# A change to a kernel

A Trainium2 kernel in raw Bass. Each change is traced through the code before it is run; then its result is given, and at the end why.

## The inputs

From the reference program:

~~~python
D_MODEL = 1024
BATCH = 1
SEQ = 256
DEPTH = 2
GRID_W = 64
CTX_LEN = 256
HEAD_DIM = 64
A_HEADS = 8
A_KV_HEADS = 2
B_HEADS = 8
NB_KH_MAX = 8
NB_KW = 16
C_HEADS = 16
C_KV_HEADS = 2
C_WINDOW = 128
Q_BLOCK = 128
D_FF = 2816
CONV_W = 3
ROPE_THETA = 10000.0
LN_EPS = 1e-5
RMS_EPS = 1e-6
NEG = -1e30
DN_ALPHA = (2 * DEPTH) ** 0.25
DN_BETA = (8 * DEPTH) ** -0.25
N_EVEN = (DEPTH + 1) // 2
N_ODD = DEPTH // 2
A_Q = A_HEADS * HEAD_DIM
A_KV = A_KV_HEADS * HEAD_DIM
B_W = B_HEADS * HEAD_DIM
EVEN_IN = A_Q + 2 * A_KV + 3 * B_W
EVEN_MIX = A_Q + B_W
C_Q = C_HEADS * HEAD_DIM
C_KV = C_KV_HEADS * HEAD_DIM
ODD_IN = C_Q + 2 * C_KV
ODD_MIX = C_Q
EPS = 1e-6
CONV_CH = 512
CONV_WIDTH = 31
N_HEADS = 8
V_DIM = 2 * HEAD_DIM
QK_W = N_HEADS * 2 * HEAD_DIM
ATTN_W = N_HEADS * V_DIM
ROPE_BASE = 10000.0
POOL_CH = 512
POOL_WINDOWS = (2, 4, 8, 16)
POOL_GROUP = POOL_CH // len(POOL_WINDOWS)
N_BRANCH = 3
D_FF_2 = -(-(8 * D_MODEL) // (3 * 256)) * 256
N_MOD = 6
COL_A = 0
def setup_inputs(seed=0):
    out = dict(first_inputs(seed))
    for name, value in second_inputs(seed + 1).items():
        if name != "x":
            out[name + "_2"] = value
    return out
def setup_inputs(seed=0):
    import zlib
    import numpy as np
    out = dict(_drawn_inputs(seed))
    spreads = {}
    factors = {'ctx': 4.601,
     'ada_b': 5.574,
     'ev_q_gain': 8.0,
     'ev_k_gain': 8.0,
     'ev_rpb': 8.0,
     'od_sink': 8.0,
     'ffn_conv_b': 8.0,
     'g_pre_mix_2': 6.291,
     'g_post_mix_2': 6.661,
     'b_gate_2': 8.0,
     'conv_b_2': 8.0,
     'conv_ln_g_2': 8.0,
     'conv_ln_b_2': 8.0,
     'lam_q1_2': 8.0,
     'lam_k1_2': 8.0,
     'lam_q2_2': 3.695,
     'lam_k2_2': 4.314,
     'subln_g_2': 8.0,
     'g_pre_ffn_2': 5.025,
     'g_post_ffn_2': 7.005}
    for name, (base, spread) in spreads.items():
        noise = np.random.default_rng([zlib.crc32(name.encode()), seed]).standard_normal(out[name].shape)
        drawn = base * np.exp(spread * noise) if base else spread * noise
        out[name] = __import__('jax').numpy.asarray(drawn.astype(out[name].dtype))
    for name, factor in factors.items():
        out[name] = (out[name] * factor).astype(out[name].dtype)
    return out
~~~

## The kernel

This version passes the check below. Parts that the changes do not touch are left out, as marked.

~~~python
from contextlib import ExitStack
import math
import numpy as np
import concourse.bass as bass
from concourse import mybir
F32 = mybir.dt.float32
F32R = mybir.dt.float32r
ALU = mybir.AluOpType
ACT = mybir.ActivationFunctionType
AX_X = mybir.AxisListType.X
P = 128
D = 1024
KC = D // P
S = 256
TOK = 2 * S
TT = TOK // P
HD = 64
FF = 2816
FC = FF // P
GRID_W = 64
# ... lines 21 to 27 left out
POOL_PAD = 8
# ... lines 29 to 31 left out
RING = 4
# ... lines 33 to 35 left out
SLAB = 8
DOWN = [6, 5, 6, 5]
def columns(spec):
    at, out = 0, {}
# ... lines 40 to 44 left out
                   ("q_gain", 1), ("k_gain", 1), ("sink", 16)])
V2, NV2 = columns([("mod_b", 48), ("g_pre_mix", 8), ("g_post_mix", 8), ("g_pre_ffn", 8), ("g_post_ffn", 8),
# ... lines 47 to 54 stand in the diff
        self.name, self.groups, self.tiles, self.n, self.kind, self.halved = name, groups, tiles, n, kind, halved
        self.emptied = emptied if isinstance(emptied, tuple) else (emptied, emptied)
        self.per = len(tiles)
        self.step = 8 if name.startswith("branch") else RING if self.per == 1 else 2
    def tiles_of(self, g, j):
        return self.tiles[j]
    def halved_at(self, g):
        return self.halved
# ... lines 63 to 69 stand in the diff
        if l == 0:
            plan += [Linear("ev_qk", 13, [8], TOK, "scalar"), Linear("ev_v", 5, [8], TOK, "scalar")]
            modulation(1, 0, 1, 2)
            modulation(1, 1, 0, 1)
# ... lines 74 to 101 left out
    for i, L in enumerate(plan):
        L.next = plan[i + 1] if i + 1 < len(plan) else None
        L.slab0, L.half0 = slab, half
        L.empty0 = dict(emptied)
        L.before = dict(last)
# ... lines 107 to 114 left out
def build(nc, T):
    LIN, ORDER = plan_linears()
    ctx = ExitStack()
    with ctx:
        def sem(name):
            return ctx.enter_context(nc.semaphore(name))
        bank = [ctx.enter_context(nc.psum_tensor(f"bank{i}", [P, 512], F32)) for i in range(8)]
# ... lines 122 to 126 left out
        def view(name, at, words, dt=F32):
            return nc.alloc_sbuf_tensor_at(name, [P, words], dt, offset=at)
        def sb(name, words):
            return view(name, region(words), words)
        R_H, R_L = region(KC * TOK), region(KC * TOK)
        R_1, R_2, R_C = region(24 * TOK), region(24 * TOK), region(8 * TOK)
        R_W, R_WH = region(RING * SLAB * P), region(RING * SLAB * P)
        X_ = sb("x", KC * TOK)
        BIG = view("big", R_1, 24 * TOK)
        QK_ = view("qk", R_2, 16 * TOK)
# ... lines 137 to 139 left out
        SC_ = view("conv_space", R_C, 8 * TOK)
        TMP_ = sb("tmp", 2 * TOK)
        RS_ = sb("rstd", TOK)
        raw = view("ring", R_W, RING * SLAB * P)
        vec = sb("vec", 2 * NV)
# ... lines 145 to 151 stand in the diff
        smax = sb("smax", NS)
        ssum = sb("ssum", NS)
        srec = sb("srec", NS)
        ssink = sb("ssink", NS)
# ... lines 156 to 162 left out
        X, QK, G, SC = chunks(X_, KC), chunks(QK_, 16), chunks(BIG, 24), chunks(SC_, 8)
        HH, HL, FH, FL, OH = chunks(HH_, KC), chunks(HL_, KC), chunks(FH_, FC), chunks(FL_, FC), chunks(OHL, 16)
        HS, O = chunks(HF, KC), chunks(LF, KC)
# ... lines 166 to 182 left out
        MASKB = BIG[:, 22 * TOK:22 * TOK + 2 * S].rearrange("p (q t) -> p q t", q=2)
# ... lines 184 to 190 stand in the diff
        OUTB = [bank[7], bank[1]]
        def vcol(layer, at, n=1):
            return vec[:, bass.ds(at + NV * (layer % 2), n)]
        landed = [sem(f"slab_landed{i}") for i in range(RING)]
        slab_done = sem("slab_done")
# ... lines 196 to 202 stand in the diff
        half_ready = sem("scalar_streams_ready")
        h_ready = sem("both_halves_ready")
        rows_copied, mod_turned, mod_stored = sem("mod_rows_copied"), sem("mod_turned"), sem("mod_stored")
# ... lines 206 to 247 left out
        class At:
            def __init__(self, L, g, u, turn):
                self.L, self.g, self.u, self.turn = L, g, u, turn
            def over(self, k):
                return self.g // k if self.turn is None else self.turn * (self.L.step // k) + self.u // k
            def full(self):
                return self.g * self.L.per + (self.L.per + self.L.slab0)
            def emptied(self, back=0):
                L, who = self.L, self.L.emptied[self.u % 2]
                if L.emptied[0] == L.emptied[1]:
                    return emptied[who], self.g + (L.empty0[who] + 1 - back)
                return emptied[who], self.over(2) + (L.empty0[who] + 1 - back // 2)
            def slot(self, j):
                return (self.L.slab0 + self.u * self.L.per + j) % RING * SLAB * P
            def landed(self, j):
                L = self.L
                n = L.slab0 + (self.g if self.turn is None else self.u) * L.per + j
                use = n // RING + 1
                if self.turn is not None:
                    use = self.turn * (L.step * L.per // RING) + use
                s = landed[(L.slab0 + self.u * L.per + j) % RING]
                return s, use * 16
            def halved(self, j):
                L = self.L
                return self.g * L.per + (L.half0 + j + 1)
            def later(self, k):
                L = self.L
                j = k % L.per
                if self.turn is not None:
                    u = self.u + k // L.per
                    return At(L, self.turn * L.step + u, u, self.turn), j
                g = self.g + k // L.per
                if g < L.groups:
                    return At(L, g, g % L.step, None), j
                if L.next is None or L.next.kind == "rows":
                    return None
                k -= (L.groups - self.g) * L.per
                N = L.next
                return At(N, k // N.per, k // N.per, None), k % N.per
        def turns(eng, L, body, ahead=None):
# ... lines 288 to 308 left out
        def units_pair(qchunk, kchunk, chunk0, vcols, tiles, mask, sink, shared):
            out = []
            for c in range(8 if sink else 4):
                for half in range(2):
                    rows = slice(HD * half, HD * half + HD)
                    for qt in tiles:
# ... lines 315 to 320 left out
                        out.append(dict(
# ... lines 322 to 324 left out
                            rows=rows, out=O[rows, chunk0 + c, qt * P:(qt + 1) * P]))
            return out
        def units_diff(tiles):
            out = []
            for h in range(8):
                for qt in tiles:
# ... lines 331 to 334 left out
                    out.append(dict(subs=subs, T=keys.stop - keys.start, mask=None, diff=True, sink=None,
                                    v=[VT[:, k0 + t, h * P:(h + 1) * P] for t in range((keys.stop - keys.start) // P)],
                                    rows=slice(0, P), out=O[:, h, qt * P:(qt + 1) * P]))
            return out
        ATT = {
# ... lines 340 to 346 left out
        MODS = {"2_0_2": (1, TMP[:, 1, :]), "2_1_1": (1, TMP[:, 1, :])}
        for name in ("1_0_1", "1_1_0", "1_1_2"):
            MODS[name] = (0, SC[:, 7, :])
        for name in ("1_0_2", "1_1_1", "2_0_0"):
# ... lines 351 to 356 stand in the diff
            return bank[6 if MODS[name][0] == 1 else MODS[name][0]]
# ... lines 358 to 367 left out
        def _(sp):
            sp.dma_start(cvec[:, :], T["cvecs"]).then_inc(cvec_in, 16)
            for L in ORDER:
                w = T["w_" + L.name]
                def load(at):
                    for j in range(L.per):
                        n = at.g * L.per + (L.slab0 + j)
                        if not (isinstance(n, int) and n < RING):
                            sp.wait_ge(slab_done, n - (RING - 1))
# ... lines 377 to 384 left out
                        sp.dma_start(raw[:, at.slot(j):at.slot(j) + words], src[:, 0:words]).then_inc(at.landed(j)[0], 16)
                turns(sp, L, load)
            sp.wait_ge(x_ready, X_READS + 32)
            sp.dma_start(T["out"], X[:, :, 0:S]).then_inc(out_sem, 16)
            sp.wait_ge(out_sem, 16)
        @block.tensor
        def _(pe):
            n = Tally()
            def linear(name, rhs, waits=(), extra=None, arriving=None):
# ... lines 394 to 408 left out
                def tile(at, j, i, kc):
                    out = bank[at.u % 2][:, 0:L.n]
                    tiles = L.tiles_of(at.u, j)
                    cols = slice(at.slot(j) + i * P, at.slot(j) + (i + 1) * P)
                    first, last = kc == 0, j == L.per - 1 and i == tiles - 1
                    if L.halved_at(at.u):
                        high, low = rhs(kc, at)
                        pe.matmul(out, wh[:, cols], high, start=first, stop=False)
                        pe.matmul(out, wh[:, cols], low, start=False, stop=False)
                        ins = pe.matmul(out, wl[:, cols], high, start=False, stop=last)
                    else:
                        ins = pe.matmul(out, raw[:, cols], rhs(kc, at), start=first, stop=last)
                    if i == tiles - 1:
                        ins.then_inc(slab_done, 1)
                def arrived(kc):
                    pe.wait_ge(arriving[0], arriving[1] + kc + 1)
                def group(at):
# ... lines 426 to 439 left out
                    kc = 0
# ... lines 441 to 447 left out
                    if extra is not None:
                        extra(at.g)
                turns(pe, L, group)
            def mod_slab(name, k):
# ... lines 452 to 481 stand in the diff
                    pe.wait_ge(ready, n[ready])
                    ins = pe.matmul(bank[b][:, 0:width], ONES, src(c), start=(c == 0), stop=(c == chunks - 1))
                ins.then_inc(stat_done, 1)
            def rope(chunk, after):
# ... lines 486 to 489 left out
                pe.matmul(bank[2 + n["rope"] % 2][:, 0:S], ROT, chunk, start=True, stop=True).then_inc(rope_mm, 1)
# ... lines 491 to 508 left out
            def attend(name):
                units, beside = ATT[name], BESIDE[name]
                outs = OUTB[0:1] if units[0]["diff"] else OUTB
                pace = len(units) // (16 * len(beside))
# ... lines 513 to 515 left out
                def scores(u):
                    for i, (q, k) in enumerate(units[u]["subs"]):
# ... lines 518 to 520 left out
                        pe.matmul(SCORES[j % score_banks][:, 0:units[u]["T"]], q, k, start=True, stop=True).then_inc(sc_done, 1)
# ... lines 522 to 540 left out
                for u in range(len(units)):
                    if u + AHEAD < len(units):
# ... lines 543 to 558 stand in the diff
                n["sub"] += len(units) * spu
                n["unit"] += len(units)
# ... lines 561 to 568 left out
            def of_f(w):
                return lambda kc, at: (FH[:, kc, 0:w], FL[:, kc, 0:w])
            def stored():
                n["mod"] += 1
                pe.wait_ge(mod_stored, n["mod"])
# ... lines 574 to 580 stand in the diff
                    keep_busy(BUSY[w][0])
                stat(lambda c: HS[:, 0, 0:w], 1, w, presum, 2)
                if name:
                    mod_slab(name, 3)
                else:
                    keep_busy(BUSY[w][1])
# ... lines 587 to 602 stand in the diff
                            pe.wait_ge(hroot_ready, g - 1)
                        pe.matmul(bank[6 + g % 2][:, :], HEADS, QK[:, 8 + g, :], start=True, stop=True).then_inc(hsum_done, 1)
# ... lines 605 to 631 left out
                else:
                    layer_norm(w, "2_0_1")
            for l in range(2):
# ... lines 635 to 643 stand in the diff
                if l == 0:
                    mod_turn("2_0_1")
# ... lines 646 to 665 left out
                def head_sum(h):
                    pe.wait_ge(sub_sq, 8 * l + h + 1)
                    if h >= 2:
                        pe.wait_ge(root_ready, ROOTS + 13 * l + 2 + h - 1)
# ... lines 670 to 676 stand in the diff
                mod_turn(BESIDE[f"diff_{l}"][0])
                stored()
                linear(f"merge_{l}", lambda kc, at: (OH[:, kc, 0:w], OH[:, 8 + kc, 0:w]), arriving=coming())
# ... lines 680 to 691 left out
                stat(lambda c: QK[:, 8 + c, 0:w], KC, w, sq_ready, 3)
# ... lines 693 to 699 stand in the diff
                    stored()
# ... lines 701 to 710 left out
        def _(act):
            n = Tally()
            def ahead(what):
# ... lines 714 to 717 left out
                cols = slice(at.slot(j), at.slot(j) + at.L.tiles_of(at.u, j) * P)
                nc.scalar.copy(wh[:, cols], raw[:, cols]).then_inc(high_ready, 1)
            def products(name, body):
                turns(act, LIN[name], body, ahead)
            def copies(name, dst, scale=lambda g: False, after=None):
                L = LIN[name]
                def one(at):
                    act.wait_ge(slab_done, at.full())
# ... lines 726 to 736 left out
            def values_by_token(name, spaces, beside=None):
                L = LIN[name]
                def turned(c):
# ... lines 740 to 742 left out
                    nc.scalar.copy(VT[:, :, c * P:(c + 1) * P], src).then_inc(value_copied, 1)
                def one(at):
                    act.wait_ge(slab_done, at.full())
                    nc.scalar.copy(spaces[at.g % 2], bank[at.u % 2][:, :]).then_inc(emptied["scalar"], 1)
                    if beside is not None:
                        beside(at.g)
                    if at.g:
# ... lines 750 to 761 stand in the diff
                    if not (isinstance(at.g, int) and at.g < 2):
                        act.wait_ge(row_ready, at.g + (n["row"] - 1))
                    for s in range(ns):
                        cols = slice(s * S, s * S + S)
# ... lines 766 to 780 left out
            def high(dst, src, count, w, ready=None):
                for c in range(count):
# ... lines 783 to 785 left out
                    nc.scalar.copy(dst(c)[:, 0:w], src(c)[:, 0:w]).then_inc(hh_ready, 1)
            def high_out(c):
                w = TOK if n["layer"] == 0 else S
                nc.scalar.copy(OH[:, c, 0:w], O[:, c, 0:w]).then_inc(hh_ready, 1)
            def modulate(l, k, kind, shift, ns, rooted, L=None, before=None):
                mine = range(ns) if rooted else range(ns - 1)
                for step in range(KC + 2):
# ... lines 793 to 795 left out
                    if 0 <= c < KC and len(mine):
# ... lines 797 to 803 left out
                        for s in mine:
                            cols = slice(s * S, s * S + S)
# ... lines 806 to 810 left out
                    if c >= 0:
# ... lines 812 to 816 left out
                            act.wait_ge(t_ready, n["t"])
# ... lines 818 to 828 stand in the diff
                    act.wait_ge(norm_ready, n["norm"])
                    nc.scalar.activation(X[:, c, 0:w], X[:, c, 0:w], ACT.Identity,
                                         scale=vcol(vl, V1["ln_g"] + 8 * ln + c),
                                         bias=vcol(vl, V1["ln_b"] + 8 * ln + c)).then_inc(x_ready, 1)
                if modulation is None:
                    act.wait_ge(ctx_in, 16)
                    for c in range(KC + 1):
                        if c < KC:
                            gains(c)
                        if c:
                            act.wait_ge(x_ready, n["x"] + c)
                            nc.scalar.activation(QK[:, 7 + c, :], X[:, c - 1, :], ACT.Square).then_inc(sq_ready, 1)
                else:
                    modulate(*modulation, before=gains)
                n["x"] += KC
            def attend(name, finish, vl=0):
                units, beside = ATT[name], BESIDE[name]
                pace = len(units) // (16 * len(beside))
# ... lines 847 to 863 left out
                def copy(u):
                    act.wait_ge(tr_done, u0 + u + 1)
                    if u0 + u >= 2:
                        act.wait_ge(pv_done, u0 + u - 1)
                    w = units[u]["T"]
                    nc.scalar.copy(PROBT[u % 2][:, 0:w], bank[5 + u % 2][:, 0:w]).then_inc(pt_ready, 1)
                for u in range(AHEAD):
                    exps(u)
                for u in range(len(units)):
                    if u + AHEAD < len(units):
                        exps(u + AHEAD)
                    copy(u)
                    c = chunk_over(name, u - 2)
# ... lines 877 to 890 stand in the diff
            for l in range(2):
                act.wait_ge(lam_ready, l + 1)
                nc.scalar.activation(small[:, 6 + 2 * l:8 + 2 * l], small[:, 2 + 2 * l:4 + 2 * l], ACT.Exp).then_inc(lam_exp, 1)
            for l in range(2):
                w, ns = (TOK, 2) if l == 0 else (S, 1)
# ... lines 896 to 918 left out
                act.wait_ge(o_ready, n["unit"])
# ... lines 920 to 926 stand in the diff
                def high_last(f, u, count):
                    act.wait_ge(prod_ready, count)
                    nc.scalar.copy(FH[:, bass.ds(f - 1, 1), 0:w], SC[:, u:u + 1, 0:w]).then_inc(fh_ready, 1)
                def conv3(at):
                    f, first = at.over(2), isinstance(at.g, int) and at.g < 2
                    act.wait_ge(slab_done, at.full())
# ... lines 933 to 945 left out
                high_last(FC, 2, n["hid"] + FC)
# ... lines 947 to 955 stand in the diff
                    act.wait_ge(x_ready, X_READS + 16 * l)
                    for c in range(KC):
# ... lines 958 to 967 stand in the diff
                        if at.g >= 4:
                            act.wait_ge(*At(at.L, at.g - 3, (at.g - 3) % 4, None).emptied())
                        nc.scalar.activation(TMP[:, at.g // 2 % 2, 0:w], bank[0][:, 0:w],
# ... lines 971 to 977 left out
                def gate(first):
                    def one(at):
                        act.wait_ge(slab_done, at.full())
# ... lines 981 to 989 left out
                for c in range(4):
                    n["norm"] += 1
                    act.wait_ge(norm_ready, n["norm"])
                    nc.scalar.activation(CV[:, c, 0:w], CV[:, c, 0:w], ACT.Silu, scale=vcol(l, V2["conv_ln_g"] + c),
                                         bias=vcol(l, V2["conv_ln_b"] + c)).then_inc(silu_c, 1)
                products(f"gate_{l}_2", gate(GATES[2]))
                def scaled(at):
                    act.wait_ge(slab_done, at.full())
# ... lines 998 to 1006 left out
                for h in range(8):
# ... lines 1008 to 1010 left out
                    nc.scalar.copy(OH[:, h, 0:w], O[:, h, 0:w]).then_inc(hh_ready, 1)
                begin(LIN[f"merge_{l}"], ahead)
                def merged(at):
                    act.wait_ge(merge_step, n["merge"] + 8 + at.g + 1)
                    nc.scalar.copy(HH[:, at.g, 0:w], G[:, at.g, 0:w]).then_inc(hh_ready, 1)
                products(f"merge_{l}", merged)
                n["merge"] += 16
                def plain(name, y, sq):
                    def one(at):
                        act.wait_ge(slab_done, at.full())
# ... lines 1021 to 1025 left out
                plain(f"out_{l}", QK[:, 0:8, :], QK[:, 8:16, :])
                for c in range(KC):
# ... lines 1028 to 1038 stand in the diff
                    nc.scalar.copy(FH[:, bass.ds(f - 1, 1), 0:w], SC[:, u:u + 1, 0:w]).then_inc(fh_ready, 1)
                def silu_half(at):
                    f = at.over(2)
                    if at.u % 2 == 0:
                        act.wait_ge(slab_done, at.full())
                        if not (isinstance(at.g, int) and at.g < 4):
                            act.wait_ge(hid_ready, f + (n["hid"] - 1))
                        nc.scalar.activation(SC[:, at.u, 0:w], bank[0][:, 0:w], ACT.Silu).then_inc(emptied["scalar"], 1)
                        if not (isinstance(at.g, int) and at.g < 2):
                            high_hidden(f, (at.u + 2) % 4, f + at.L.empty0["vector"])
                products(f"up2_{l}", silu_half)
# ... lines 1050 to 1057 stand in the diff
            n = Tally()
            own = Own(dve, dve_own)
            def ahead(what):
# ... lines 1061 to 1064 left out
                cols = slice(at.slot(j), at.slot(j) + at.L.tiles_of(at.u, j) * P)
                v.tensor_tensor(wl[:, cols], raw[:, cols], wh[:, cols].bitcast(F32), ALU.subtract).then_inc(low_ready, 1)
            def products(name, body=None):
                turns(dve, LIN[name], body, ahead)
            def mod_store(name):
                b, _ = MODS[name]
                block, l, i = (int(x) for x in name.split("_"))
# ... lines 1072 to 1078 stand in the diff
                for s in range(2):
                    src = columns_bank(name)[:, 0:32].rearrange("p (j s) -> p j s", s=2)[:, :, s]
                    ins = v.tensor_tensor(MOD[:, k, rows, s], src, vcol(l, V["mod_b"] + 16 * i, 16), ALU.add)
                ins.then_inc(mod_stored, 1)
                dve.wait_ge(mod_stored, n["mod"])
# ... lines 1084 to 1103 left out
            def modulate(l, k, kind, shift, ns, rooted, L=None, before=None):
                lag = 2 if before is not None else 0
                w = ns * S
                for step in range(KC + lag + 2):
# ... lines 1108 to 1110 left out
                    if 0 <= c < KC:
                        if rooted:
                            ins = v.tensor_tensor(O[:, c, 0:w], X[:, c, 0:w], RS_[:, 0:w], ALU.mult)
                        else:
                            if before is not None:
                                dve.wait_ge(x_ready, n["x"] + c + 1)
                            cols = slice((ns - 1) * S, ns * S)
# ... lines 1118 to 1153 left out
            def layer_norm(w, modulation=None):
                centre(X, KC, w, 1.0 / D)
                inverse(w)
                if modulation is None:
                    normed(X, KC, w)
                else:
                    modulate(*modulation, before=lambda c: v.tensor_tensor(
                        X[:, c, 0:w], X[:, c, 0:w], RS_[:, 0:w], ALU.mult).then_inc(norm_ready, 1))
                    n["norm"] += KC
                n["x"] += KC
                dve.wait_ge(x_ready, n["x"])
# ... lines 1165 to 1174 left out
            def attend(name, lam=None, finish=None, opens=None):
# ... lines 1176 to 1196 left out
                def normalise(u):
# ... lines 1198 to 1200 left out
                    cols = slice(j % NS, j % NS + spu)
# ... lines 1202 to 1212 left out
                def store(u):
                    dve.wait_ge(pv_done, u0 + u + 1)
                    v.tensor_copy(units[u]["out"], outs[u % len(outs)][units[u]["rows"], 0:P]).then_inc(o_ready, 1)
# ... lines 1216 to 1231 left out
                if opens is not None:
                    begin(LIN[opens], ahead)
                if not units[0]["diff"]:
# ... lines 1235 to 1240 stand in the diff
            v.tensor_scalar(nsink[:, :], vcol(1, V1["sink"], 16), -1.0, None, ALU.mult).then_inc(small_ready, 1)
            v.tensor_scalar(small[:, 13:14], vcol(0, V1["q_gain"]), SCALE, None, ALU.mult).then_inc(small_ready, 1)
            dve.wait_ge(small_ready, 4)
            dve.wait_ge(lam_in, 16)
# ... lines 1245 to 1253 left out
            for l in range(2):
                w, ns = (TOK, 2) if l == 0 else (S, 1)
                n["layer"] = l
                if l == 0:
# ... lines 1258 to 1260 left out
                    dve.wait_ge(bias_in, 16 * (8 * 4))
# ... lines 1262 to 1290 left out
                def product_last(u, count):
                    dve.wait_ge(sig_ready, count)
                    v.tensor_tensor(SC[:, u, 0:w], SC[:, u, 0:w], SC[:, u + 1, 0:w], ALU.mult).then_inc(prod_ready, 1)
# ... lines 1294 to 1320 left out
            for l in range(2):
                w, ns = (TOK, 2) if l == 0 else (S, 1)
# ... lines 1323 to 1332 left out
                def unit(at):
                    if at.u % 2:
                        i = at.g // 2
                        dve.wait_ge(slab_done, at.full())
# ... lines 1337 to 1360 left out
                def beside(share, first):
# ... lines 1362 to 1379 left out
                def gate_product(at, c, space):
                    dve.wait_ge(slab_done, at.full())
                    t = G[:, space, 0:w]
                    v.tensor_tensor(t, bank[at.u % 2][:, 0:w], t, ALU.mult).then_inc(emptied["vector"], 1)
# ... lines 1384 to 1409 left out
                def post_norm(k, y):
# ... lines 1411 to 1413 left out
                    for c in range(KC):
                        own.wait(own.n - KC + 1 + c)
                        for s in range(ns):
                            cols = slice(s * S, s * S + S)
# ... lines 1418 to 1433 left out
                def hidden(at):
                    f = at.over(2)
                    if at.u % 2:
                        if not (isinstance(at.g, int) and at.g < 2):
                            low_last(f, (at.u + 1) % 4, f + n["fh"])
                        dve.wait_ge(slab_done, at.full())
# ... lines 1440 to 1448 left out
        def _(pool):
            g = nc.gpsimd
            n = Tally()
# ... lines 1452 to 1457 stand in the diff
            pool.wait_ge(h_ready, 1)
            pool.dma_start(MASKB, T["masks"][0]).then_inc(mask_in, 16)
            pool.dma_start(MASKC, T["masks"][1]).then_inc(mask_in, 16)
            rpb = T["rpb"]
            wide = rpb.shape[2] // GRID_W
            for h in range(8):
                for qt in range(2):
                    for r in range(2):
# ... lines 1466 to 1469 left out
                        pool.dma_start(dst, src).then_inc(bias_in, 16)
# ... lines 1471 to 1490 left out
            for l in range(2):
                if l == 1:
                    pool.wait_ge(h_ready, 4 * KC)
                    pool.dma_start(X[:, :, S:TOK], T["ctx2"]).then_inc(ctx_in, 16)
# ... lines 1495 to 1497 left out
                pool.dma_start(vec[:, l * NV:l * NV + NV2], T["vecs2"][l]).then_inc(vec_in, 16)
            for l in range(2):
                ns = 2 - l
# ... lines 1501 to 1503 left out
                for i in range(4):
# ... lines 1505 to 1515 left out
                    for e in range(2):
                        cols = slice(0, POOL_PAD) if e == 0 else slice(S - POOL_PAD, S)
# ... lines 1518 to 1521 left out
                    g.tensor_tensor(out, out, PP[:, i, 0:ns, POOL_PAD:POOL_PAD + S], ALU.subtract).then_inc(pool_ready, 1)
                sum_squares(f"out_{l}", QK[:, 8:16, :])
                sum_squares(f"down2_{l}", O)
def kernel(**inputs):
# ... lines 1526 to 1530 left out
    def cols(x):
        return x.reshape(-1, P).T
# ... lines 1533 to 1540 left out
    def paired(w, heads, axis):
        shape = w.shape
        t = w.reshape(shape[:axis] + (heads, HD) + shape[axis + 1:])
        order = [i + heads // 2 * j for i in range(heads // 2) for j in range(2)]
        return np.take(t, order, axis).reshape(shape)
    arrays = {}
# ... lines 1547 to 1554 stand in the diff
    arrays["w_ev_v"] = pack(ev, [5, 14, 15, 16, 17])
    arrays["w_mix1_0"] = pack(np.concatenate([paired(eo[0:512], 8, 0), eo[512:]], 0))
# ... lines 1557 to 1559 left out
    arrays["w_od_v"] = pack(ow[:, D + P:])
    arrays["w_mix1_1"] = pack(paired(a["od_w_out"][0], 16, 0))
    vecs1, vecs2 = [], []
# ... lines 1563 to 1571 stand in the diff
        vecs1.append(np.concatenate(
            [cols(a["ada_b"][l]), cols(a["ln_g"][l]), cols(a["ln_b"][l])]
            + [cols(a["ffn_conv_w"][l, j])[:, two] for j in range(3)]
# ... lines 1575 to 1599 left out
    arrays["rpb"] = np.tile(np.pad(a["ev_rpb"][0], ((0, 0), (0, 0), (pad, pad))), (1, 1, GRID_W))
# ... lines 1601 to 1605 left out
    ang = np.concatenate([by_row, by_row, by_col, by_col], 1).T
    rot = np.zeros((P, P), np.float32)
    for i in range(P):
# ... lines 1609 to 1621 stand in the diff
    window = np.abs(t[None, :] - t[:, None]) <= 128
    arrays["masks"] = np.stack([np.where(m, 0.0, NEG).astype(np.float32).reshape(2, P, S).transpose(1, 0, 2)
# ... lines 1624 to 1635 left out
~~~

## The check

Each version is built for the chip and then run in the instruction-level simulator with its race detector on. The run must end, and the outputs must be finite and agree with the reference within bounds. A version can fail by a data race, a semaphore race, a deadlock, NaN or inf, wrong values, a read of memory that it has not written, or a refusal by the build. The simulator fills memory that was never written with NaN and refuses most reads of bytes that still belong to an earlier tile. The race detector takes semaphore waits and drains, with what follows from them, as order. Queue order serves between TensorE's matmuls and transposes, except in the row-tile case below; on another engine it does not order a compute instruction's write after an earlier compute instruction's read, whatever the distance. It also counts as data races, when nothing orders them, two engines on one PSUM bank and 32-partition quadrant, reads included; two matmuls from different row tiles of one tiling mode into one bank and quadrant; and two Pool instructions in which different Q7 cores both read or both write the same 16 partitions, the cores being counted from each operand's start partition. A wait on an engine's compute instruction covers its earlier compute instructions. Most reads of SBUF or PSUM bytes last written under another tensor's name are refused, padding included.

## Change 1, to the kernel above

~~~diff
--- before.py
+++ after.py
@@ -47,8 +47,12 @@
                    ("b_gate", 24), ("conv_w", 4 * CONV_TAPS), ("conv_b", 4), ("conv_ln_g", 4), ("conv_ln_b", 4),
                    ("subln_g", 1), ("pool_scale", 4)])
 NV = max(NV1, NV2)
-C_COS, C_SIN, C_ONE, C_ID, C_ROT, C_HEAD, C_EDGE = 0, S, 2 * S, 2 * S + P, 2 * S + 2 * P, 2 * S + 3 * P, 2 * S + 4 * P
-NCONST = C_EDGE + 4 * 2 * POOL_PAD
+C_COS, C_SIN, C_ONE, C_ID, C_ROT, C_EDGE = 0, S, 2 * S, 2 * S + P, 2 * S + 2 * P, 2 * S + 3 * P
+C_PICK = C_EDGE + 4 * 2 * POOL_PAD
+NCONST = C_PICK + 16
+MOD_ROWS = 16
+MOD_AT = MOD_ROWS - 2
+NCVEC = MOD_AT + 16 * MOD_ROWS
 ROOTS, NORMS, X_READS = 4, 4 * KC, 4 * KC
 class Linear:
     def __init__(self, name, groups, tiles, n, emptied, kind="features", halved=True):
@@ -63,7 +67,7 @@
 def plan_linears():
     plan = []
     def modulation(b, l, *parts):
-        plan.extend(Linear(f"mod{b}_{l}_{i}", 4, [8] * 4, 2, "vector", "rows", False) for i in parts)
+        plan.extend(Linear(f"mod{b}_{l}_{i}", 8, [8] * 2, 2, "vector", "rows", False) for i in parts)
     modulation(1, 0, 0)
     for l in range(2):
         n = TOK if l == 0 else S
@@ -145,7 +149,7 @@
         con = sb("con", NCONST)
         mod = sb("mod", 4 * 96)
         mods = sb("mod_derived", 2 * 4 * 16)
-        cvec = sb("cvec", 32)
+        cvec = sb("cvec", NCVEC)
         small = sb("small", 16)
         nsink = sb("minus_sink", 16)
         NS = 32
@@ -184,7 +188,8 @@
         MASKC = BIG[:, 23 * TOK:23 * TOK + 2 * S].rearrange("p (q t) -> p q t", q=2)
         COS, SIN = con[:, C_COS:C_COS + S], con[:, C_SIN:C_SIN + S]
         ONES, IDENT = con[:, C_ONE:C_ONE + P], con[:, C_ID:C_ID + P]
-        ROT, HEADS = con[:, C_ROT:C_ROT + P], con[:, C_HEAD:C_HEAD + P]
+        ROT, HEADS = con[:, C_ROT:C_ROT + P], SC[:, 5, 0:P]
+        PICK = con[:, C_PICK:C_PICK + 16]
         PROB = [HS[:, i, :] for i in range(6)]
         PROBT = [HS[:, 6 + i, :] for i in range(2)]
         SCORES = [bank[i] for i in (2, 3, 4, 0)]
@@ -196,7 +201,7 @@
         emptied = {"scalar": sem("banks_emptied_by_scalar"), "vector": sem("banks_emptied_by_vector")}
         act_step, dve_step, pool_step = sem("act_step"), sem("dve_step"), sem("pool_step")
         const_in, cvec_in, vec_in, mask_in, x_in, ctx_in = sem("const_in"), sem("cvec_in"), sem("vec_in"), sem("mask_in"), sem("x_in"), sem("ctx_in")
-        bias_in, lam_in = sem("bias_in"), sem("lam_in")
+        bias_in, lam_in, heads_in, rows_clear = sem("bias_in"), sem("lam_in"), sem("heads_in"), sem("mod_rows_clear")
         silu_c = sem("silu_c_ready")
         high_ready, low_ready = sem("weights_high_ready"), sem("weights_low_ready")
         t_ready, hh_ready = sem("values_to_halve"), sem("high_half_ready")
@@ -351,6 +356,7 @@
             MODS[name] = (0, SC[:, 6, :])
         for name in ("1_0_0", "2_0_1", "2_1_0", "2_1_2"):
             MODS[name] = (6, SC[:, 7, :])
+        MOD_SIDE = {"1_0_2": 256, "1_1_1": 256, "2_0_0": 256}
         BESIDE = {"global": ("1_0_1", "1_0_2"), "near": ("1_1_0", "1_1_1"), "window": ("1_1_2", "2_0_0"),
                   "diff_0": ("2_0_2",), "diff_1": ("2_1_1",)}
         def columns_bank(name):
@@ -452,30 +458,25 @@
                 L, (b, _) = LIN["mod" + name], MODS[name]
                 g, j = divmod(k, L.per)
                 at = At(L, g, g % L.step, None)
+                side = MOD_SIDE.get(name, 0)
                 pe.wait_ge(*at.landed(j))
-                for i in range(2):
-                    kc = 2 * j + i
-                    vec0 = 16 * (int(name[0]) - 1) + 2 * kc
-                    ins = pe.matmul(bank[b][32 * g:32 * g + 2, :], cvec[:, vec0:vec0 + 2],
-                                    raw[:, at.slot(j) + 512 * i:at.slot(j) + 512 * (i + 1)],
-                                    start=(kc == 0), stop=(kc == KC - 1))
+                for q in range(4):
+                    vec0 = MOD_AT + MOD_ROWS * (8 * (int(name[0]) - 1) + 4 * j + q) - 2 * g
+                    ins = pe.matmul(bank[b][32 * q:32 * q + MOD_ROWS, side:side + 256], cvec[:, vec0:vec0 + MOD_ROWS],
+                                    raw[:, at.slot(j) + 256 * q:at.slot(j) + 256 * (q + 1)],
+                                    start=(k == 0), stop=(k == 15))
                 ins.then_inc(slab_done, 1)
-            def mod_rows(name, groups=range(4)):
-                for k in range(4 * groups.start, 4 * groups.stop):
+            def mod_rows(name, slabs=range(16)):
+                for k in slabs:
                     mod_slab(name, k)
             def mod_turn(name):
                 b, space = MODS[name]
-                n["rows"] += 4
-                if not n["rows waited"] >= n["rows"]:
-                    pe.wait_ge(rows_copied, n["rows"])
-                for g in range(4):
-                    q = slice(32 * g, 32 * g + 2)
-                    if g:
-                        pe.wait_ge(mod_turned, n["rows"] - 4 + g)
-                    for i in range(4):
-                        col = (4 * g + i) * 2
-                        ins = pe.transpose(columns_bank(name)[:, col:col + 2], space[q, i * P:(i + 1) * P], IDENT[q, q])
-                    ins.then_inc(mod_turned, 1)
+                n["rows"] += 1
+                pe.wait_ge(rows_copied, n["rows"])
+                for t in range(2):
+                    ins = pe.matmul(columns_bank(name)[:, 16 * t:16 * t + 16], space[:, t * P:(t + 1) * P], PICK,
+                                    start=True, stop=True)
+                ins.then_inc(mod_turned, 1)
             def stat(src, chunks, width, ready, b):
                 for c in range(chunks):
                     n[ready] += 1
@@ -543,16 +544,13 @@
                         scores(u + AHEAD)
                     if u % pace == 0:
                         k = u // pace
-                        if k >= 16 and k % 4 == 0:
-                            pe.wait_ge(rows_copied, n["rows"] + (k - 16) // 4 + 1)
                         mod_slab(beside[k // 16], k % 16)
                     turn(u)
                     if u:
                         values(u - 1)
                 values(len(units) - 1)
                 if len(beside) == 2:
-                    n["rows waited"] = n["rows"] + 8
-                    pe.wait_ge(rows_copied, n["rows"] + 8)
+                    pe.wait_ge(rows_copied, n["rows"] + 2)
                     for part in beside:
                         mod_turn(part)
                         stored()
@@ -574,7 +572,7 @@
             def keep_busy(count):
                 for _ in range(count):
                     pe.matmul(bank[4][:, 0:S], ONES, COS, start=True, stop=True)
-            def layer_norm(w, name=None, rest=range(0)):
+            def layer_norm(w, name=None):
                 for k in range(3 if name else 0):
                     mod_slab(name, k)
                 if not name:
@@ -587,16 +585,16 @@
                 stat(lambda c: O[:, c, 0:w], KC, w, sq_ready, 3)
                 if not name:
                     keep_busy(BUSY[w][2])
-                if name:
-                    mod_rows(name, rest)
             pe.wait_ge(silu_c, 1)
             pe.wait_ge(const_in, 16)
+            pe.wait_ge(rows_clear, 1)
             mod_rows("1_0_0")
             mod_turn("1_0_0")
             for l in range(2):
                 w = TOK if l == 0 else S
                 if l == 0:
                     linear("ev_qk", of_h(TOK), arriving=coming())
+                    pe.wait_ge(heads_in, 16)
                     def head_norm(g):
                         pe.wait_ge(hsq_ready, g + 1)
                         if g >= 2:
@@ -635,9 +633,9 @@
                 w = TOK if l == 0 else S
                 stat(lambda c: QK[:, 8 + c, :], KC, TOK, sq_ready, 3)
                 if l == 0:
-                    mod_rows("2_0_1", range(1, 4))
+                    mod_rows("2_0_1", range(4, 16))
                 else:
-                    mod_rows("2_1_0", range(3, 4))
+                    mod_rows("2_1_0", range(12, 16))
                     mod_turn("2_1_0")
                     stored()
                 linear(f"glu_{l}", of_h(w), arriving=coming())
@@ -670,7 +668,7 @@
                     pe.matmul(bank[2 + h % 2][:, 0:w], ONES, QK[:, h, 0:w], start=True, stop=True).then_inc(stat_done, 1)
                 head_sum(0)
                 pe.wait_ge(o_ready, n["unit"])
-                pe.wait_ge(rows_copied, n["rows"] + 4)
+                pe.wait_ge(rows_copied, n["rows"] + 1)
                 linear(f"branch_{l}", lambda kc, at: (CV, PM)[at.g % 2][:, kc, 0:w],
                        [(silu_c, 1 + 4 * (l + 1)), (emptied["scalar"], g4.empty0["scalar"] + 4)],
                        extra=lambda g: head_sum((g + 1) // 2) if g % 2 and g < 15 else None)
@@ -693,7 +691,7 @@
                 if l == 0:
                     keep_busy(BUSY[w][2])
                 if l == 1:
-                    mod_rows("2_1_2", range(3, 4))
+                    mod_rows("2_1_2", range(12, 16))
                     mod_turn("2_1_2")
                 linear(f"up2_{l}", of_h(w), arriving=coming())
                 if l == 1:
@@ -750,12 +748,11 @@
                         turned(at.g - 1)
                 products(name, one)
                 turned(L.groups - 1)
-            def mod_copy(name, groups=range(4)):
+            def mod_copy(name):
                 L, (b, space) = LIN["mod" + name], MODS[name]
-                for g in groups:
-                    act.wait_ge(slab_done, At(L, g, g % L.step, None).full())
-                    q = slice(32 * g, 32 * g + 2)
-                    nc.scalar.copy(space[q, :], bank[b][q, :]).then_inc(rows_copied, 1)
+                side = MOD_SIDE.get(name, 0)
+                act.wait_ge(slab_done, At(L, 7, 1, None).full())
+                nc.scalar.copy(space[:, 0:256], bank[b][:, side:side + 256]).then_inc(rows_copied, 1)
             def gated(name, k, gate, ns):
                 def one(at):
                     act.wait_ge(slab_done, at.full())
@@ -818,11 +815,9 @@
                         nc.scalar.copy(HH[:, c, 0:ns * S], O[:, c, 0:ns * S]).then_inc(hh_ready, 1)
                     if step == BEGIN and L is not None:
                         begin(L, ahead)
-            def layer_norm(ln, vl, w, name, modulation=None):
+            def layer_norm(ln, vl, w, modulation=None):
                 n["stat"] += 1
                 squares(lambda c: X[:, c, 0:w], lambda c: O[:, c, 0:w], KC, cent_ready)
-                if name is not None:
-                    mod_copy(name, range(1))
                 root(3, w, 1.0 / D, 0)
                 def gains(c):
                     n["norm"] += 1
@@ -877,14 +872,15 @@
                     if c is not None:
                         act.wait_ge(o_ready, u0 + u - 2)
                         finish(c)
-                    g, rest = divmod(u - 1, 4 * pace)
+                    g, rest = divmod(u - 1, 16 * pace)
                     if g > 0 and rest == 0:
-                        mod_copy(beside[(g - 1) // 4], range((g - 1) % 4, (g - 1) % 4 + 1))
-                mod_copy(beside[-1], range(3, 4))
+                        mod_copy(beside[g - 1])
+                mod_copy(beside[-1])
                 n["sub"] += len(units) * spu
                 n["unit"] += len(units)
             act.wait_ge(cvec_in, 16)
-            nc.scalar.activation(cvec[:, :], cvec[:, :], ACT.Silu).then_inc(silu_c, 1)
+            pairs = cvec[:, MOD_AT:NCVEC].rearrange("p (k s) -> p k s", k=16)[:, :, 0:2]
+            nc.scalar.activation(pairs, pairs, ACT.Silu).then_inc(silu_c, 1)
             mod_copy("1_0_0")
             act.wait_ge(vec_in, 32)
             act.wait_ge(small_ready, 3)
@@ -920,7 +916,7 @@
                 high_out(KC - 1)
                 gated(f"mix1_{l}", l, 16, ns)
                 L = LIN[f"up1_{l}"]
-                layer_norm(0, l, w, None, (l, l, 1, 24, ns, False))
+                layer_norm(0, l, w, (l, l, 1, 24, ns, False))
                 def silu_last(u, count):
                     act.wait_ge(emptied["vector"], count)
                     nc.scalar.activation(SC[:, u, 0:w], SC[:, u, 0:w], ACT.Silu).then_inc(sig_ready, 1)
@@ -947,9 +943,9 @@
                 n["hid"] += FC
                 gated(f"down1_{l}", l, 40, ns)
                 if l == 0:
-                    layer_norm(1, l, w, None, (1, 1, 0, 0, 2, False))
+                    layer_norm(1, l, w, (1, 1, 0, 0, 2, False))
                 else:
-                    layer_norm(1, l, w, "2_0_1")
+                    layer_norm(1, l, w)
             for l in range(2):
                 w, ns = (TOK, 2) if l == 0 else (S, 1)
                 if l == 1:
@@ -958,10 +954,10 @@
                         nc.scalar.activation(QK[:, 8 + c, :], X[:, c, :], ACT.Square).then_inc(sq_ready, 1)
                 root(3, TOK, 1.0 / D, 1)
                 if l == 1:
-                    mod_copy("2_1_0", range(3, 4))
+                    mod_copy("2_1_0")
                 modulate(l, 2 + l, 0, 0, 2, True, LIN[f"glu_{l}"])
                 if l == 0:
-                    mod_copy("2_0_1", range(1, 4))
+                    mod_copy("2_0_1")
                 def gate_half(at):
                     if at.u % 2 == 0:
                         act.wait_ge(slab_done, at.full())
@@ -1028,11 +1024,9 @@
                     act.wait_ge(x_ready, X_READS + 16 * l + c + 1)
                     nc.scalar.activation(QK[:, 8 + c, 0:w], X[:, c, 0:w], ACT.Square).then_inc(sq_ready, 1)
                 L = LIN[f"up2_{l}"]
-                if l == 1:
-                    mod_copy("2_1_2", range(3))
                 root(3, w, 1.0 / D, 1)
                 if l == 1:
-                    mod_copy("2_1_2", range(3, 4))
+                    mod_copy("2_1_2")
                 modulate(l, 2 + l, 1, 24, ns, True, L if l == 1 else None)
                 def high_hidden(f, u, count):
                     act.wait_ge(emptied["vector"], count)
@@ -1050,8 +1044,6 @@
                 high_hidden(FC, 2, L.empty0["vector"] + FC)
                 n["hid"] += FC
                 plain(f"down2_{l}", HS, O)
-                if l == 0:
-                    mod_copy("2_1_0", range(3))
         @block.vector
         def _(dve):
             v = nc.vector
@@ -1072,7 +1064,7 @@
                 k = 2 * (block - 1) + l
                 V = (V1, V2)[block - 1]
                 n["mod"] += 1
-                dve.wait_ge(mod_turned, 4 * n["mod"])
+                dve.wait_ge(mod_turned, n["mod"])
                 if block == 2 and i == 0:
                     dve.wait_ge(vec_in, 16 * (3 + l))
                 rows = slice(16 * i, 16 * i + 16)
@@ -1235,6 +1227,7 @@
                     for part in BESIDE[name]:
                         mod_store(part)
                 dve.wait_ge(o_ready, n["unit"])
+            v.memset(bank[6][:, 0:256], 0.0).then_inc(rows_clear, 1)
             v.memset(small[:, 0:1], LN_EPS).then_inc(small_ready, 1)
             v.memset(small[:, 1:2], RMS_EPS).then_inc(small_ready, 1)
             dve.wait_ge(vec_in, 32)
@@ -1452,6 +1445,7 @@
             own = Own(pool, pool_step)
             pool.dma_start(con[:, :], T["consts"]).then_inc(const_in, 16)
             pool.dma_start(TMP_[:, 0:8 * HD], T["lam"]).then_inc(lam_in, 16)
+            pool.dma_start(HEADS, T["heads"]).then_inc(heads_in, 16)
             pool.dma_start(vec[:, 0:NV1], T["vecs1"][0]).then_inc(vec_in, 16)
             pool.dma_start(vec[:, NV:NV + NV1], T["vecs1"][1]).then_inc(vec_in, 16)
             pool.dma_start(X[:, :, :], T["x"]).then_inc(x_in, 16)
@@ -1547,8 +1541,9 @@
     x = np.concatenate([by_feature(a["x"][0]), by_feature(a["ctx"][0])], 2)
     arrays["x"] = x
     arrays["ctx2"] = by_feature(a["ctx_2"][0])
-    arrays["cvecs"] = np.concatenate([np.stack([cols(a["c" + s][0]), cols(a["c_ctx" + s])], 2).reshape(P, 16)
-                                      for s in ("", "_2")], 1)
+    pairs = np.stack([np.stack([cols(a["c" + s][0]), cols(a["c_ctx" + s])], 2) for s in ("", "_2")], 1).reshape(P, 16, 2)
+    arrays["cvecs"] = np.zeros((P, NCVEC), np.float32)
+    arrays["cvecs"][:, MOD_AT:].reshape(P, 16, MOD_ROWS)[:, :, 0:2] = pairs
     ew, eo = a["ev_w_in"][0], a["ev_w_out"][0]
     ev = np.concatenate([paired(ew[:, 0:512], 8, 1), ew[:, 512:]], 1)
     arrays["w_ev_qk"] = pack(ev, [0, 1, 2, 3, 4, 6, 7, 8, 9, 10, 11, 12, 13])
@@ -1563,9 +1558,9 @@
     two = zip_groups(FC)
     for l in range(2):
         for b, w in ((1, a["ada_w"][l]), (2, a["w_mod_2"][l])):
-            t = w.reshape(4, 2, P, 12, 512).transpose(3, 0, 2, 1, 4).reshape(12, 4, P, 2 * 512)
+            t = w.reshape(2, 4, P, 3, 2, 8, P).transpose(3, 5, 0, 2, 1, 4, 6).reshape(3, 8, 2, P, 4 * 256)
             for i in range(3):
-                arrays[f"w_mod{b}_{l}_{i}"] = t[4 * i:4 * i + 4]
+                arrays[f"w_mod{b}_{l}_{i}"] = t[i]
         arrays[f"w_up1_{l}"] = pack(a["ffn_w_up"][l], two)
         arrays[f"w_down1_{l}"] = pack(a["ffn_w_down"][l])
         wide = lambda v: np.broadcast_to(v, (P, v.shape[-1]))
@@ -1609,13 +1604,15 @@
         low = i % half < half // 2
         rot[i + half // 2 if low else i - half // 2, i] = -1.0 if low else 1.0
     head = np.kron(np.eye(2), np.ones((HD, HD)))
+    pick = np.tile(np.eye(32)[:, 0:16], (4, 1))
     edge = []
     for w in POOL_WINDOWS:
         count = np.clip(t + w // 2, 0, S) - np.clip(t - w // 2, 0, S)
         edge += [w / count[:POOL_PAD], w / count[-POOL_PAD:]]
     arrays["consts"] = np.concatenate(
-        [np.tile(np.cos(ang), (2, 1)), np.tile(np.sin(ang), (2, 1)), np.ones((P, P)), np.eye(P), rot, head,
-         np.broadcast_to(np.concatenate(edge), (P, 8 * POOL_PAD))], 1).astype(np.float32)
+        [np.tile(np.cos(ang), (2, 1)), np.tile(np.sin(ang), (2, 1)), np.ones((P, P)), np.eye(P), rot,
+         np.broadcast_to(np.concatenate(edge), (P, 8 * POOL_PAD)), pick], 1).astype(np.float32)
+    arrays["heads"] = head.astype(np.float32)
     col = t % GRID_W
     first = np.clip(col - 8, 0, GRID_W - 16)
     near = (col[None, :] >= first[:, None]) & (col[None, :] < first[:, None] + 16)
~~~

### Trace

1. The hunks in order, without judgement.
 - Constants: `C_HEAD` goes, `C_PICK` (16 columns), `MOD_ROWS` = 16, `MOD_AT` = 14 and `NCVEC` = 270 come.
 - Plan: modulation linears go from 4 groups of 4 slabs to 8 groups of 2.
 - SBUF: `cvec` grows to 270 words. `HEADS` moves to `SC[:, 5, 0:P]`, and `PICK` is a view of `con`.
 - Semaphores: `heads_in` and `rows_clear` are added.
 - `MOD_SIDE` puts 1_0_2, 1_1_1 and 2_0_0 at columns 256:512 of their bank.
 - TensorE: `mod_slab`, `mod_rows`, `mod_turn`, the waits in `attend`, and the slab ranges in `layer_norm`, 2_0_1, 2_1_0 and 2_1_2 change.
 - ScalarE: `mod_copy` makes one copy per part, and its call places and the SiLU view change.
 - VectorE: the `mod_turned` count changes, and bank 6 gets a memset.
 - Pool: one DMA loads `HEADS`.
 - Host: `cvecs`, `w_mod`, `consts` and `heads` are repacked.

2. Does the sliding stationary window pick the right pair? `vec0 = MOD_AT + MOD_ROWS * (8 * (int(name[0]) - 1) + 4 * j + q) - 2 * g`. With m the pair index, the pair is at 14+16m and the window is [14+16m-2g, 30+16m-2g). For g=0, m=0 it is 14..29, with the pair at offset 0. For g=7, m=0 it is 0..15, with the pair at offset 14. For g=0, m=15 it is 254..269, and 270 is the width. The preceding pair ends at 16m-1 and the window starts no lower than 16m; the next pair starts at 30+16m, just outside. All other columns are host zeros, and SiLU touches only `pairs`. Correct.

3. Do the groups accumulate properly? Each of 16 slabs issues four matmuls into partitions 32q..32q+15, 256 columns. `start=(k == 0)` clears each quadrant once; later groups add zeros to others' rows and their own value to rows 2g, 2g+1. K is 128 throughout, so the tiles differ only in column position, not row tile. The output at start partition 32q is legal. For the half at 256, `start` clears the whole bank's bits in that quadrant, but the part at side 0 has already issued its k=15, so no sum is lost.

4. Does the fold back to columns agree with the weights? The host array is `reshape(2, 4, P, 3, 2, 8, P)`, giving i, g, j, p, q, t, c after the transpose. A row 32q+2g+s of the bank holds q's partial sum for column 128t+c. `PICK` sums the four quadrants into column 2g+s, and `mod_turn` places it at 16t+2g+s = 2(8t+g)+s. `mod_store` reads `(j s)` with j = 8t+g, which is feature chunk 8t+g. Correct.

5. Are the unused rows 16..31 finite, since zero times NaN in the `PICK` product is NaN? For 1_0_0 bank 6 is first cleared by `v.memset(bank[6][:, 0:256], 0.0).then_inc(rows_clear, 1)` and TensorE waits `rows_clear` 1. Banks 0 and 1 have by then been filled on all partitions by the `ev_qk` and `ev_v` linears, 512 columns wide. The rows are stale but finite.

6. Slab bookkeeping: each part still has 16 slabs. `At(L, 7, 1, None).full()` is 7·2+2+slab0 = slab0+16, the last one. With `step` 2 the slot is (slab0+2(g%2)+j)%4, equal to the running index modulo 4. The ranges 4..15 and 12..15 follow earlier counts of 3 plus one in `layer_norm` (0..3) and twelve elsewhere, whose lines for the twelve are left out. `rows_copied` is now one per part, and the waits of +1 and +2 match.

7. `HEADS` is written by a Pool DMA, and `pe.wait_ge(heads_in, 16)` stands before `head_norm`. The other users of chunk 5 of the conv space in that interval are in left-out lines, so this stays open in either direction.

8. What went with the removed wait in `attend`? Before, `if k >= 16 and k % 4 == 0: pe.wait_ge(rows_copied, ...)` kept the second part's write to a quadrant behind the copy of that quadrant. Now the second part writes 256:512 with no wait, while ScalarE copies `bank[b][:, side:side + 256]` of the first part. For "global", `MODS["1_0_1"]` and `MODS["1_0_2"]` both name bank 0. The columns are disjoint, but the bank and the quadrants are the same. Is the access otherwise ordered?

9. Place of the copy: `g, rest = divmod(u - 1, 16 * pace)` with `mod_copy(beside[g - 1])` runs at u = 16·pace+1. Units: `units_pair` with a sink yields 8·2 heads per query tile; over two tiles that is 32, so pace = 32//32 = 1. For four pairs over four tiles it is also 32. Take pace 1, so the copy comes at ScalarE's u=17, after `copy(17)`.

10. TensorE's side: slab 16 is issued at u=16, slab 17 at u=17 before `turn(17)`, slab 18 at u=18 before `turn(18)`. ScalarE's `copy(17)` waits `tr_done` for unit 17, so the matmuls of slabs 16 and 17 precede the ScalarE copy. Slab 18 does not: nothing ScalarE waited on covers it.

11. Does TensorE wait for the copy before slab 18? At u=17 the loop ends with `values(16)`, which can need at most `copy(16)`'s `pt_ready`. At u=18 it issues `scores(18 + AHEAD)`. Its wait lines are left out, but a score bank is freed by an exponential of an earlier unit; exponentials at ScalarE's u=17 come at the head of that iteration, ahead of `copy(17)` and `mod_copy`. Then `mod_slab` waits only `at.landed(j)`, fed by SP's wait on `slab_done`, which TensorE itself increments. The first printed handover past the copy is `copy(18)`'s `pt_ready`, consumed by `values(18)` at the end of u=19. Slabs 18 and 19 are therefore unordered with the ScalarE read.

12. Does a larger pace close it? With pace 2 the copy comes at u=33 and slab 17 at u=34, again before `values(33)`, so the gap remains.

13. Does the disjoint column range help? The Trainium skill's PSUM page states that a TensorE write and a ScalarE read on one bank and 32-partition quadrant collide even at disjoint columns, and says to guard by bank × quadrant. The copy reads all 128 partitions, and each slab writes all four quadrants. The check counts such a pair as a data race. The same pair recurs in "near" (1_1_0, 1_1_1) and "window" (1_1_2, 2_0_0), all bank 0.

14. The end of `attend` is sound: `pe.wait_ge(rows_copied, n["rows"] + 2)` precedes the folds into bank 0, so only the middle of the loop is exposed.

15. Ranking: the arithmetic, layout, counts and clearing hold. The unguarded bank 0 sharing between slabs 18 and 19 and the copy of 1_0_1 in "global" is the first fault met, lacking any ordering edge in the printed lines. The forecast is a data race in the form of a PSUM bank conflict.

Verdict before the run: it fails with a data race (chance of passing: 7 in 100).

### Result

The version failed with a data race.

~~~text
PsumBankConflict: PSUM bank conflict (core 0): Activation READ(bank0) and the earlier PE WRITE(bank0) both use PSUM bank 0, partitions 0-31, and nothing orders them: the earlier instruction is PE instruction #730 and engine Activation is only synchronized with PE instructions through #724.
Prior Instruction I-2928 :  PE Matmult wait:S[slab_landed0]>=224 out=[dt.float32@bank0_set+256:[[512, 16], [1, 256]]] in=[dt.float32@ring_58_set:[[4096, 128], [1, 256]], dt.float32@cvec_63_set+12:[[270, 128], [1, 16]]] start_tensor_calc=False stop_tensor_calc=False tile_size=(128, 32) tile_position=(0, 0) 
Current Instruction I-14494 : ACT TensorCopy wait:S[slab_done]>=50 out=[dt.float32@conv_space_55_set+3584:[[4096, 128], [1, 256]]] in=[dt.float32@bank0_set:[[512, 128], [1, 256]]]  update:S[mod_rows_copied]++1
~~~

## Trying a fix

Steps 8 to 11 found it. `cvec+12` means g = 1, j = 0, q = 0: slab 18, PE #730, writing bank 0 at column 256; Activation's copy of columns 0:256 knows PE only through #724. TensorE must await that copy at u = `16 * pace + 2`.

~~~diff
--- before.py
+++ after.py
@@ -543,4 +543,6 @@
                     if u + AHEAD < len(units):
                         scores(u + AHEAD)
+                    if u == 16 * pace + 2:
+                        pe.wait_ge(rows_copied, n["rows"] + 1)
                     if u % pace == 0:
                         k = u // pace
~~~

The copy follows `copy(16 * pace + 1)`, which needs the turn TensorE has just issued, so the wait is neither too early to deadlock nor too late for slab 18. The `attend` body is shared, so all three two-part cases are covered; the diff ones never reach that unit. Left-out waits and the reuse of chunk 5 for `HEADS` could still hide a second fault. Chance of passing: 77 in 100.

The patched version passed the check.

The pass confirms that the wait closes the race without a deadlock and that no second fault stops the check; the patched version was not run on a chip. It cures the fault and keeps the column split and single copy. TensorE gives up running ahead of the copy. "must await that copy at u = `16 * pace + 2`" is too narrow: with pace 1, a wait after `turn(17)` and before slab 18 gives the order too.

## Why change 1 failed

The rule that decides the case is in the check, and the Trainium skill's PSUM page bears it out: two engines on one bank and 32-partition quadrant collide, even at disjoint columns. Before the change, `pe.wait_ge(rows_copied, n["rows"] + (k - 16) // 4 + 1)` kept the second part's writes to a quadrant behind the first part's copy of that quadrant. By that page the kernel would also go wrong on the chip if the two accesses overlap in time: `PSUM_COLLISION`, and mostly wrong data read.

The trace in hindsight. The forecast was right, by the right cause. Steps 8 to 11 decided it, and the message confirms it for slab 18.

Step 9's 32 units rest on tile lists left out. Step 11's inclusion of slab 19 rests on score waits left out; the message names only slab 18. The recurrence in "near" and "window" was not reported by the failing run. The patched version guards all three with the same wait.

Step 7's doubt about `HEADS` and step 6's unseen `mod_slab` calls are not touched by the message. The patched version leaves both as the change made them and adds only the wait, so its pass shows that neither fails the check.

To carry over. When a change replaces per-quadrant PSUM waits by a split of the bank's columns, check that every other engine's read of the bank is still ordered against TensorE's next writes there. Disjoint columns do not separate them; the bank and 32-partition quadrant decide.
